# A change to a kernel

A Trainium2 kernel in raw Bass. Each change is traced through the code before it is run; then its result is given, and at the end why.

## The inputs

From the reference program:

~~~python
D_MODEL = 1024
BATCH = 1
SEQ = 512
DEPTH = 2
N_A = (DEPTH + 1) // 2
N_B = DEPTH - N_A
GLA_HEADS = 4
QK_DIM = D_MODEL // 2
V_DIM = D_MODEL
DK = QK_DIM // GLA_HEADS
DV = V_DIM // GLA_HEADS
GATE_RANK = 16
GATE_NORMALIZER = 16.0
CHUNK = 64
A_IN_DIM = 2 * QK_DIM + V_DIM + GATE_RANK + V_DIM
SB_HEADS = 16
SB_HEAD_DIM = D_MODEL // SB_HEADS
SB_DIM = SB_HEADS * SB_HEAD_DIM
Q_BLOCK = 128
N_GROUPS = 4
EXPERTS_PER_GROUP = 4
N_EXPERTS = N_GROUPS * EXPERTS_PER_GROUP
TOP_K = 2
D_EXPERT = D_MODEL // 2
RMS_EPS = 1e-6
kernel_name = "yoco_gla_stickbreaking_hmoe"
_drawn_inputs = setup_inputs
def setup_inputs(seed: int = 0) -> dict:
    key = jax.random.key(seed)
    ks = iter(jax.random.split(key, 32))
    f32 = jnp.float32
    def nrm(shape, scale):
        return jax.random.normal(next(ks), shape, f32) * scale
    def gain(shape):
        return 1.0 + 0.01 * jax.random.normal(next(ks), shape, f32)
    D = D_MODEL
    return {
        "x": jax.random.normal(next(ks), (BATCH, SEQ, D), f32),
        "a_norm": gain((N_A, D)),
        "a_w_in": nrm((N_A, D, A_IN_DIM), D ** -0.5),
        "a_w_gk2": nrm((N_A, GATE_RANK, QK_DIM), GATE_RANK ** -0.5),
        "a_b_gk2": nrm((N_A, QK_DIM), 0.01),
        "a_o_norm": gain((N_A, DV)),
        "a_w_out": nrm((N_A, V_DIM, D), V_DIM ** -0.5),
        "kv_norm": gain((D,)),
        "w_kv": nrm((D, 2 * SB_DIM), D ** -0.5),
        "b_norm": gain((N_B, D)),
        "b_w_q": nrm((N_B, D, SB_DIM), D ** -0.5),
        "b_w_out": nrm((N_B, SB_DIM, D), SB_DIM ** -0.5),
        "m_norm": gain((DEPTH, D)),
        "m_w_group": nrm((DEPTH, D, N_GROUPS), D ** -0.5),
        "m_b_group": nrm((DEPTH, N_GROUPS), 0.01),
        "m_w_expert": nrm((DEPTH, D, N_EXPERTS), D ** -0.5),
        "m_b_expert": nrm((DEPTH, N_EXPERTS), 0.01),
        "m_w_gate": nrm((DEPTH, N_EXPERTS, D, D_EXPERT), D ** -0.5),
        "m_w_up": nrm((DEPTH, N_EXPERTS, D, D_EXPERT), D ** -0.5),
        "m_w_down": nrm((DEPTH, N_EXPERTS, D_EXPERT, D), D_EXPERT ** -0.5),
        "final_norm": gain((D,)),
    }
def setup_inputs(seed=0):
    import zlib
    import numpy as np
    out = dict(_drawn_inputs(seed))
    spreads = {}
    factors = {'a_b_gk2': 3.748,
     'kv_norm': 4.57,
     'b_norm': 7.94,
     'm_b_group': 2.79,
     'm_b_expert': 3.998,
     'final_norm': 5.898}
    for name, (base, spread) in spreads.items():
        noise = np.random.default_rng([zlib.crc32(name.encode()), seed]).standard_normal(out[name].shape)
        drawn = base * np.exp(spread * noise) if base else spread * noise
        out[name] = __import__('jax').numpy.asarray(drawn.astype(out[name].dtype))
    for name, factor in factors.items():
        out[name] = (out[name] * factor).astype(out[name].dtype)
    return out
~~~

## The kernel

This version passes the check below. Parts that the changes do not touch are left out, as marked.

~~~python
from contextlib import ExitStack
import concourse.bass as bass
import numpy as np
from concourse import mybir
F32 = mybir.dt.float32
F32R = mybir.dt.float32r
BF16 = mybir.dt.bfloat16
I32 = mybir.dt.int32
U32 = mybir.dt.uint32
ALU = mybir.AluOpType
ACT = mybir.ActivationFunctionType
AX = mybir.AxisListType
P = 128
D = 1024
T = 512
NT = T // P
KT = D // P
# ... lines 18 to 24 left out
NCH = T // CHUNK
SH, SD = 16, 64
PAIRS = SH // 2
ZW = [T - P * i for i in range(NT)]
ZA, ZB, ZG = slice(0, 2 * T), slice(2 * T, 3 * T), slice(3 * T, 5 * T)
ZPARTS = [ZA, ZB, ZG]
ZC = 5 * T // 2
# ... lines 32 to 35 left out
CAP = 96
# ... lines 37 to 42 left out
STEPS_OVER = (T - 1) // CAP
XG = 4
STEPS = 4
BK = 4
BN = 512
# ... lines 48 to 62 left out
def trunk(nc, x, a_norm, a_w_in, a_w_gk2, a_b_gk2, a_o_norm, a_w_out, kv_norm, w_kv, b_norm, b_w_q,
          b_w_out, m_norm, m_w_group, m_b_group, m_w_expert, m_b_expert, m_w_gate, m_w_up, m_w_down,
          final_norm, out):
    with ExitStack() as ctx:
# ... lines 67 to 70 left out
        rows = nc.dram_tensor("normed_rows", [T, D], F32).ap()
# ... lines 72 to 76 left out
        xn = sb("xn", [P, NT, D])
        with nc.sbuf_tensor("xT_f", [P, 4, BW], F32) as xT_f:
            pass
        xT_hi = sb("xT_hi", [P, KT, T], F32R)
        xT_lo = sb("xT_lo", [P, KT, T], F32R)
# ... lines 82 to 92 left out
        with nc.sbuf_tensor("pad_r", [P, 14336 + DV], F32R) as pad_r:
# ... lines 94 to 96 left out
        pad = sb("pad", [P, 14336 + DV])
# ... lines 98 to 101 left out
        before = sb("before", [P, P], BF16)
# ... lines 103 to 122 left out
        over = sb("over", [1, MAX_OVER + 1], I32)
        def region(start, width):
            return pad[:, start:start + width]
        raw_slots = [raw[:, s, :] for s in range(RAW)]
        hi_slots, lo_slots = ([w[:, s, :] for s in range(SPLIT)] for w in (w_hi, w_lo))
        pair_slots = [t[:, 2 * n:2 * n + 2, :] for t in (raw, w_f, xT_f) for n in range(2)]
        pair_slots.append(xn[:, :, :].rearrange("p (b i) n -> p b (i n)", b=2))
        for layer in range(LAYERS):
            hi_slots.append(pad_r[:, 4096 * layer:4096 * layer + BW])
            lo_slots.append(pad_r[:, 4096 * layer + BW:4096 * layer + 2 * BW])
        qT = region(0, 2048).rearrange("p (h t) -> p h t", h=GH)
        kT = region(2048, 2048).rearrange("p (h t) -> p h t", h=GH)
        kinv = region(4096, 2048).rearrange("p (h t) -> p h t", h=GH)
        gate = region(6144, 2048).rearrange("p (h t) -> p h t", h=GH)
        lrT = pad[0:RANK, 4096:4096 + T]
        wgk2 = pad[0:RANK, 4096 + T:4096 + 2 * T]
        v = region(8192, 4096).rearrange("p (i n) -> p i n", i=NT)
        states = [region(n, 1024).rearrange("p (h e) -> p h e", h=GH) for n in (12288, 13312, 2048, 3072)]
        reset = region(12288, T)
        onorm = region(14336, DV)
        sg = raw[:, 2:4, :].rearrange("p s n -> p (s n)").rearrange("p (i n) -> p i n", i=NT)
        cum = xn[:, 0:2, :].rearrange("p a (b t) -> p (a b) t", b=2)
        kT1 = region(0, 4096).rearrange("p (q t) -> p q t", q=KT)
        qT1 = region(4096, 4096).rearrange("p (q t) -> p q t", q=KT)
# ... lines 147 to 152 stand in the diff
        xg = pad[0:CAP, 3072:3072 + D]
        sil2, hid2, y2 = region(4096, 3 * P), region(4608, 3 * P), region(5120, 6 * P)
        xe = [s_f[:, ZC * n:ZC * n + KT * CAP].rearrange("p (k c) -> p k c", k=KT) for n in range(2)]
        he = [s_f[:, n:n + BK * CAP].rearrange("p (k c) -> p k c", k=BK) for n in (ZC + KT * CAP, KT * CAP)]
        sil = pad[0:CAP, 4096:4096 + F]
        hid = pad[0:CAP, 4608:4608 + F]
        y_sb = pad[0:CAP, 8192:8192 + D]
        over_raw = region(9728, BW)
        last_rows = pad[0:CAP, 11776:11776 + T]
        ht_over = [pad_r[:, 12288 + n * BK * CAP:12288 + (n + 1) * BK * CAP].rearrange("p (k c) -> p k c", k=BK) for n in (0, 1)]
        y_rows = [xn[:, i, :] for i in range(NT)] + [region(D * i, D) for i in range(NT)]
        rstd_row = region(12800, T)
        xg_hi, xg_lo = (t[:, 0:KT * CAP].rearrange("p (k c) -> p k c", k=KT) for t in (s_hi, s_lo))
        lr_hi, lr_lo = (t[:, 0:KT * RANK].rearrange("p (k c) -> p k c", k=KT) for t in (s_hi, s_lo))
        diag = region(13312 + P, NT * P).rearrange("p (i t) -> p i t", i=NT)
        gain_rows = pad[0:5 * KT, 13312:13312 + P]
        free = [6144]
        def scratch(*shape):
            n = int(np.prod(shape))
            free[0] += n
            t = region(free[0] - n, n)
# ... lines 174 to 176 left out
        lg = region(13312, NT * NR).rearrange("p (i e) -> p i e", i=NT)
        beats = region(13312 + NT * NR, 4 * NT * NR)
# ... lines 179 to 199 left out
        hT = [region(9216 + D * n, D) for n in range(2)]
# ... lines 201 to 214 left out
        A = sems("gains_loaded small_loaded hi_done act_chain ssq_done rs_first xT_hi_done panel_out lr_hi_done first_hi bc_out "
                 "gate_ln gate_exp ktok_out half_squared o_squared xn_scaled router_exp z_exp z_ln "
                 "weights_done oT_hi_done hT_out router_loaded rows_stored")
        V = sems("lo_done first_lo dve_chain gains_out qk_out lr_ready ms_ready diag_ready xn_ready xT_lo_done h_half gates_in "
                 "gate_abs gate_cum q_dec k_inv gate_toend k_toend att_out state_done og_ready r_ready hT_half "
                 "group_diff second_diff sel_ready places_ready tokens_ready quads_ready pos_ready last_list combined rstd_ready z_abs L_done L_lo_done oT_lo_done")
        M = sems("gains_tr bc_done blk_used xT_tr lr_done gates_done ktok_tr att_done upd_done inter_done out_half hT_tr logits_done "
                 "ranks_done lists_done last_tr last_done z_half za_done zb_done zg_done sums_done av_done")
        G = sems("consts pool_chain masked sg_ready L_hi_done La_lo_done gain_loaded zeroed over_ended")
# ... lines 224 to 226 left out
        E = expert_sems("first", "x_loaded1 x_loaded2 x_loaded3 x_in h_in")
# ... lines 228 to 237 left out
        ve, se, te, ge = nc.vector, nc.scalar, nc.tensor, nc.gpsimd
# ... lines 239 to 289 left out
        LAST = 4 + E_BLOCKS * (NE - 2)
        Y_STORES = 2
        def out_banks(j, half):
            return ps[:, 4 + 2 * (j % 2) + half, :]
        def h_halves(layer, j, half):
            return 2 * NT * layer + 2 * j + half + 1
        def by_group(t):
            return t.rearrange("p (g c) -> p g c", g=GROUPS)
        def out_halves(layer, j, half):
            at = 2 * half + j if layer == 0 and j < 2 else 2 * j + half
            return 2 * (NT - 1) * layer + at + 1
        def panel_banks(p):
            return slice(4 * (p % 2), 4 * (p % 2) + 4)
        def z_of(q, part):
            first = (0, 1024, 2560)[2 * q % 3] if part == 0 else 2048 if part == 1 else (0, 1024, 2560)[(2 * q + 1) % 3]
            return psf[:, first:first + (T if part == 1 else 2 * T)]
        def block_of(part, r, i):
            first = {0: T * r, 1: T * r, 2: 2 * P * r, 3: T * r + 3 * P}[i]
            return slice(first, first + ZW[i])
# ... lines 309 to 314 stand in the diff
            return psf[:, 2048 + 1024 * (i % 2):3072 + 1024 * (i % 2)]
        COMBINE = [(i, k) for i in range(NT) for k in range(2)]
        BY_PE = (1, 2, 3)
        def added(layer, i, k):
            ends = [2 if t in BY_PE else 3 for t in range(NT)]
            return sum(ends) * layer + sum(ends[:i]) + (min(k, 1) if i in BY_PE else k) + 1
        def last_banks(layer, i):
            first = D * i if layer else D * min(i, 1)
            return psf[:, first:first + D]
        XT = [0, NT, None, 2 * NT]
        def tile_banks(turn, i):
            first = D * (i % 2) + (0 if turn == 1 else 2048)
            return psf[:, first:first + D]
        def tile_of(t, i):
            return t[:, :, P * i:P * (i + 1)]
        def wait_h(eng, event, i):
            if event == 0:
                eng.wait_ge(x_loaded[i], 16)
            else:
                eng.wait_ge(V["combined"], added(event // 2 - 1, i, 2))
        def over_loop(eng, layer, tile):
# ... lines 336 to 343 left out
        def _(sp):
# ... lines 345 to 406 left out
            for i in range(NT):
# ... lines 408 to 411 left out
                sp.dma_start(out[0, i * P:(i + 1) * P, :], xn[:, i, :]).then_inc(out_stored, 16)
            sp.wait_ge(out_stored, 16 * NT)
        @block.scalar
        def _(act):
            def split(c):
                act.wait_ge(*raw_of(c))
                if used_before_split(c):
                    act.wait_ge(M["blk_used"], used_before_split(c))
                hi, raw_block = hi_slots[split_slot(c)], raw_slots[raw_slot(c)]
                if gain_of(c) is None:
                    se.copy(hi, raw_block).then_inc(A["hi_done"], 1)
                    return
                for kk in range(BK):
                    n, cols = KT * gain_of(c) + BK * (c % 2) + kk, slice(BN * kk, BN * (kk + 1))
                    ins = se.activation(hi[:, cols], raw_block[:, cols], ACT.Copy, scale=gainT[:, n:n + 1])
                    if c == 0 and kk < BK - 1:
                        ins.then_inc(A["first_hi"], 1)
                ins.then_inc(A["hi_done"], 1)
# ... lines 430 to 443 left out
            def rsqrt_first(first, last):
                norms[0] += 1
                act.wait_ge(V["ms_ready"], norms[0])
                se.activation(y1[:, first:last], ms[:, first:last], ACT.Ln).then_inc(A["act_chain"], 1)
                act.wait_ge(A["act_chain"], norms[0])
                se.activation(y0[:, first:last], y1[:, first:last], ACT.Exp, scale=-0.5).then_inc(A["rs_first"], 1)
            def out_tiles(layer):
                def squares(j, first, last, n):
                    act.wait_ge(V["h_half"], h_halves(layer, j, last // BN - 1))
                    se.activation(xn[:, j, first:last], h[:, j, first:last], ACT.Square,
# ... lines 454 to 459 left out
                def rows_out(j):
                    act.dma_start(rows[j * P:(j + 1) * P, :], xn[:, j, :]).then_inc(A["rows_stored"], 16)
# ... lines 462 to 474 left out
                se.activation(xn[:, j, :], xn[:, j, :], ACT.Copy, scale=rstd[:, j:NT]).then_inc(A["xn_scaled"], 1)
# ... lines 476 to 478 left out
                se.activation(gd, gd, ACT.Exp).then_inc(A["router_exp"], 1)
                act.wait_ge(V["second_diff"], layer + 1)
                se.activation(ex, dd, ACT.Exp).then_inc(A["router_exp"], 1)
            def squares_of(event, i):
                wait_h(act, event, i)
                junk = {0: xn[:, i, :], 2: y_rows[2 * i], 4: region(4096 + D * i, D)}[event]
                se.activation(junk, h[:, i, :], ACT.Square, accum_out=ss[:, i:i + 1]).then_inc(A["ssq_done"], 1)
            def norm_squares(event, first=0, last=NT):
                for i in range(first, last):
                    squares_of(event, i)
                rsqrt_first(first, last)
# ... lines 490 to 492 left out
            def rstd_row_out(event):
                act.wait_ge(M["bc_done"], event // 2 + 1)
                se.activation(rstd_row, ps[:, 6, :], ACT.Copy, scale=-1.0).then_inc(A["bc_out"], 1)
            def panel_out_tokens(p, last_block, dst, func=ACT.Copy):
                act.wait_ge(M["blk_used"], last_block + 1)
                for i in range(NT):
                    ins = se.activation(dst[:, i, :], ps[:, 4 * (p % 2) + i, :], func, scale=rstd[:, i:i + 1])
# ... lines 500 to 519 left out
            se.activation(cum, cum, ACT.Exp, scale=-1.0).then_inc(A["gate_ln"], 1)
            act.wait_ge(A["gate_ln"], 1)
            se.activation(cum, cum, ACT.Ln, bias=1.0).then_inc(A["gate_ln"], 1)
            split(4)
            act.wait_ge(V["gate_cum"], GH)
            se.activation(gate, cum, ACT.Exp, scale=1.0 / GATE_NORM).then_inc(A["gate_exp"], 1)
            se.activation(kinv, cum, ACT.Exp, scale=-1.0 / GATE_NORM).then_inc(A["gate_exp"], 1)
            split(5)
            act.wait_ge(V["gate_toend"], 1)
            se.activation(gate, gate, ACT.Exp, scale=1.0 / GATE_NORM).then_inc(A["gate_exp"], 1)
# ... lines 530 to 542 left out
            def o_squares(i):
                act.wait_ge(M["inter_done"], 2 * i + 1)
                o = o_of(i)
                if i < NT - 1:
                    se.copy(xn[:, i, :], o)
# ... lines 548 to 587 left out
            def y_out_of_parts(i, used, g=0, stored=None):
                act.wait_ge(M["blk_used"], number(used, g))
                if stored is not None:
# ... lines 591 to 594 left out
            def experts(layer):
# ... lines 596 to 628 left out
                if layer + 1 < LAYERS:
                    split((layer + 1) * L_BLOCKS)
                    split((layer + 1) * L_BLOCKS + 1)
                act.wait_ge(M["blk_used"], B + NE * E_BLOCKS)
                act.wait_ge(G["over_ended"], layer + 1)
                y_out(E, I + NE - 1)
                act.wait_ge(E["y_stored"], 16 * Y_STORES * (NE - 1) * (layer + 1))
            out_tiles(0)
            experts(0)
            B = L_BLOCKS
            se.preload_act_table_set(LN_EXP)
            split(B + 2)
            for i in range(NT):
                tile_hi(3, i)
                squares_of(2, i)
            rsqrt_first(0, NT)
            rstd_row_out(2)
            split(B + 3)
            panel_out_tokens(8, B + 1, v[:, :, 0:BN])
# ... lines 648 to 661 stand in the diff
                act.wait_ge(M["sums_done"], 3 * q + (2, 1, 3)[part])
                se.activation(wt[:, ZPARTS[part]], z_of(q, part), ACT.Exp).then_inc(A["weights_done"], 1)
            def oT_hi(q):
                act.wait_ge(M["av_done"], q + 1)
                se.copy(xT_hi[:, q, :], ps[:, 7, :]).then_inc(A["oT_hi_done"], 1)
# ... lines 667 to 672 stand in the diff
                    z_exp(q + 1, 0)
                    z_ln(q + 1, 0)
                weights(q, 1)
                weights(q, 0)
                if q:
                    oT_hi(q - 1)
                weights(q, 2)
                if more:
                    for part in (1, 2):
                        z_exp(q + 1, part)
                        z_ln(q + 1, part)
            oT_hi(PAIRS - 1)
            split(B + 14)
            split(B + 15)
            out_tiles(1)
            experts(1)
            se.preload_act_table_set(LN_EXP)
            norm_squares(4, 0, 2)
            norm_squares(4, 2, NT)
            act.wait_ge(V["rstd_ready"], LAYERS + 2)
            act.wait_ge(V["xn_ready"], NT * LAYERS + 2)
            se.activation(xn[:, 2, :], xn[:, 2, :], ACT.Copy, scale=rstd[:, 2:3]).then_inc(A["xn_scaled"], 1)
        @block.vector
        def _(dve):
            link = Chain(dve, V["dve_chain"])
            def split(c):
                if c:
                    dve.wait_ge(A["hi_done"], splits(c))
                lo, hi, raw_block = lo_slots[split_slot(c)], hi_slots[split_slot(c)], raw_slots[raw_slot(c)]
                if gain_of(c) is None:
                    ve.tensor_tensor(lo, raw_block, hi, ALU.subtract).then_inc(V["lo_done"], 1)
                    return
                for kk in range(BK):
                    n, cols = KT * gain_of(c) + BK * (c % 2) + kk, slice(BN * kk, BN * (kk + 1))
                    if c == 0:
                        dve.wait_ge(*((A["first_hi"], kk + 1) if kk < BK - 1 else (A["hi_done"], 1)))
                    ins = ve.scalar_tensor_tensor(lo[:, cols], raw_block[:, cols], gainT[:, n:n + 1], hi[:, cols],
                                                  ALU.mult, ALU.subtract)
                    if c == 0 and kk < BK - 1:
                        ins.then_inc(V["first_lo"], 1)
                ins.then_inc(V["lo_done"], 1)
            norms = [0]
            def refine(first, last, final=0):
                norms[0] += 1
                dve.wait_ge(A["rs_first"], norms[0])
                a, b, m, o = (t[:, first:last] for t in (y0, y1, ms, rstd))
# ... lines 719 to 726 left out
            def mean_square(event, first, last):
                dve.wait_ge(A["ssq_done"], NT * (event // 2) + last)
                ve.tensor_scalar(ms[:, first:last], ss[:, first:last], 1.0 / D, EPS, ALU.mult, ALU.add).then_inc(V["ms_ready"], 1)
# ... lines 730 to 735 left out
            def normed(use, tiles=range(NT)):
                dve.wait_ge(G["gain_loaded"], 16 * (use + 1))
                for i in tiles:
                    ve.scalar_tensor_tensor(xn[:, i, :], h[:, i, :], rstd[:, i:i + 1], gain[:, :],
                                            ALU.mult, ALU.mult).then_inc(V["xn_ready"], 1)
            def tile_lo(turn, i):
                dve.wait_ge(A["xT_hi_done"], XT[turn] + i + 1)
                ve.tensor_tensor(tile_of(xT_lo, i), tile_banks(turn, i).rearrange("p (k t) -> p k t", k=KT), tile_of(xT_hi, i),
                                 ALU.subtract).then_inc(V["xT_lo_done"], 1)
            def panel_out_features(p, last_block, dst, scale=1.0):
                dve.wait_ge(M["blk_used"], last_block + 1)
                dve.wait_ge(A["bc_out"], 1 if p < 8 else 2)
                ve.scalar_tensor_tensor(dst, ps[:, panel_banks(p), :], scale,
                                        rstd_row.unsqueeze(1).broadcast_to([P, NT, T]),
                                        ALU.mult, ALU.mult).then_inc(V["qk_out"], 1)
# ... lines 751 to 755 left out
            def out_tiles(layer):
# ... lines 757 to 769 left out
                def times_gain(half):
                    cols = slice(half * BN, (half + 1) * BN)
                    return ve.tensor_tensor(xn[:, j, cols], h[:, j, cols], gain[:, cols], ALU.mult)
# ... lines 773 to 807 left out
            ve.tensor_tensor(lr_lo, lr_raw[:, :, :], lr_hi, ALU.subtract).then_inc(V["lr_ready"], 1)
# ... lines 809 to 823 left out
            link(ve.scalar_tensor_tensor(gate, gate, 0.0, cum, ALU.min, ALU.subtract))
# ... lines 825 to 827 left out
            panel_out_features(2, 3, qT, DK ** -0.5)
            dve.wait_ge(A["gate_exp"], 1)
            dve.wait_ge(V["qk_out"], 1)
# ... lines 831 to 836 left out
            ve.tensor_tensor(gate_c, cum_c[:, :, CHUNK - 1:CHUNK].broadcast_to([P, GH * NCH, CHUNK]), cum_c,
                             ALU.subtract).then_inc(V["gate_toend"], 1)
# ... lines 839 to 841 left out
            panel_out_features(3, 5, kT)
            dve.wait_ge(V["qk_out"], 2)
# ... lines 844 to 875 left out
            def gated(i):
                refine(GH * i, GH * (i + 1))
                dve.wait_ge(G["sg_ready"], 1)
                for j in range(GH):
                    o = xn[:, i, DV * j:DV * (j + 1)]
# ... lines 881 to 905 left out
            def x_lo(S, i):
                for f in (0, 1):
                    dve.wait_ge(S["x_hi"], 2 * i + (f + 1))
                    ve.tensor_tensor(xg_lo[:, 4 * f:4 * f + 4, :],
                                     ps[:, 4 + f, 0:4 * CAP].rearrange("p (k c) -> p k c", k=4),
                                     xg_hi[:, 4 * f:4 * f + 4, :], ALU.subtract).then_inc(S["x_lo"], 1)
# ... lines 912 to 940 left out
            def h_lo(S, i, out, hi):
                dve.wait_ge(S["h_hi"], i + 1)
                ve.tensor_tensor(out, ps[:, 6, 0:BK * CAP].rearrange("p (k c) -> p k c", k=BK), hi,
                                 ALU.subtract).then_inc(S["h_lo"], 1)
            def experts(layer):
# ... lines 946 to 949 left out
                def step(i, s, turn, n, between=lambda: None, behind=lambda: None):
                    if s is not None:
# ... lines 952 to 968 left out
                def tile(j):
                    dve.wait_ge(S["turn"], j + 1)
                    x_lo(S, j)
                    for b in range(6):
                        dve.wait_ge(W["hi"], 6 * j + (b + 1))
                        ve.tensor_tensor(lo_slots[b % SPLIT], over_raw, hi_slots[b % SPLIT],
                                         ALU.subtract).then_inc(W["lo"], 1)
# ... lines 976 to 988 left out
            def tokens_in(bank, first, width):
                link(ve.tensor_copy(token_f[:, 0:width], ps[0:CAP, bank, width:2 * width]))
                tt(token[:, first:first + width], ps[0:CAP, bank, 0:width], token_f[:, 0:width], ALU.add).then_inc(V["tokens_ready"], 1)
# ... lines 992 to 996 left out
            def router(layer):
# ... lines 998 to 1005 left out
                link(tt(margin, row_sum, col_sum, ALU.subtract))
# ... lines 1007 to 1029 left out
                tt(gd, lg[:, :, 0:NG], over4(gm, NG), ALU.subtract).then_inc(V["group_diff"], 1)
                link(red(m12.rearrange("p k i -> p (k i)"), mm, AX.X, ALU.add))
                tt(dd, m12[:, 1, :], m12[:, 0, :], ALU.subtract).then_inc(V["second_diff"], 1)
                dve.wait_ge(M["lists_done"], 3 * layer + 1)
                tokens_in(4, 0, NE)
            def overflow_places(layer):
# ... lines 1036 to 1046 left out
                link(tt(ovbase, ovend, ovn, ALU.subtract),
# ... lines 1048 to 1052 left out
                link(stt(base_k, base_k, float(NE - 1), e_k, ALU.add, ALU.subtract))
# ... lines 1054 to 1102 left out
            combine(0, 0)
            combine(0, 1, (0, 1))
            tile_lo(3, 0)
            combine(0, 1, (2,))
            combine(0, 2)
            tile_lo(3, 1)
            combine(0, 3)
            for i in (2, 3):
                tile_lo(3, i)
            split(B + 2)
            norm_scale(2)
            diagonals()
            for n in range(3, 8):
                split(B + n)
            panel_out_features(10, B + 5, kT1[:, 0:4, :])
            split(B + 8)
            split(B + 9)
            panel_out_features(11, B + 7, kT1[:, 4:8, :])
            split(B + 10)
# ... lines 1122 to 1141 stand in the diff
            def late_parts(q):
                z_abs(q, 1)
# ... lines 1144 to 1153 stand in the diff
                    z_abs(q + 1, 0)
                log_om(q, 2)
                L_lo_part(q, 2)
                if q + 1 < PAIRS:
                    log_om(q + 1, 0)
                if q:
                    oT_lo(q - 1)
                if q + 1 < PAIRS:
                    late_parts(q + 1)
            oT_lo(PAIRS - 1)
            split(B + 14)
            split(B + 15)
            out_tiles(1)
            router(1)
            experts(1)
            def final_rows(i, factor=True):
                if factor:
                    normed(2, [i])
                else:
                    ve.tensor_tensor(xn[:, i, :], h[:, i, :], gain[:, :], ALU.mult).then_inc(V["xn_ready"], 1)
# ... lines 1174 to 1187 left out
        def _(pe):
# ... lines 1189 to 1205 left out
            def dense_first(p, c, turn, event, first, between, between_half, behind=lambda i: None):
# ... lines 1207 to 1213 left out
                    for kk in range(BK):
                        k, s = BK * n + kk, split_slot(c + n)
                        if by_quarters:
                            pe.wait_ge(*((V["first_lo"], kk + 1) if kk < BK - 1 else (V["lo_done"], 1)))
                        part, wide = slice(P * j, P * (j + 1)), slice(BN * kk, BN * (kk + 1))
                        ins = three(ps[:, 4 * (p % 2) + j, :], xT_hi[:, k, part], xT_lo[:, k, part],
                                    hi_slots[s][:, wide], lo_slots[s][:, wide], start=k == 0, stop=k == KT - 1)
                    if j == NT - 1:
                        ins.then_inc(M["blk_used"], 1)
                transposed_tile(turn, event, 0)
                first()
                for j in range(NT):
                    if j == NT - 1:
                        pe.wait_ge(V["xT_lo_done"], XT[turn] + NT)
                        between()
                    half(j, 0)
                    if j < NT - 1:
                        transposed_tile(turn, event, j + 1)
                        behind(j + 1)
# ... lines 1233 to 1240 stand in the diff
                        for j in range(4):
                            part = slice(P * j, P * (j + 1))
                            wide = slice(BN * kk, BN * (kk + 1))
                            cols = slice(BN * kk + P * j, BN * kk + P * (j + 1))
                            o = ps[:, 4 * (p % 2) + j, :]
                            s = split_slot(c + n)
                            if feature_major:
                                ops = hi_slots[s][:, cols], lo_slots[s][:, cols], xT_hi[:, k, :], xT_lo[:, k, :]
                            else:
                                ops = xT_hi[:, k, part], xT_lo[:, k, part], hi_slots[s][:, wide], lo_slots[s][:, wide]
                            ins = three(o, *ops, start=k == 0, stop=k == KT - 1)
                    ins.then_inc(M["blk_used"], 1)
            def gains_transposed():
                pe.wait_ge(A["gains_loaded"], 16 * 5)
                te.transpose(ps[:, 7, 0:5 * KT], gain_rows, ident[0:5 * KT, 0:5 * KT]).then_inc(M["gains_tr"], 1)
            pe.wait_ge(G["consts"], 1)
            def gate_input(k):
                if k == 0:
                    pe.wait_ge(V["lr_ready"], 2)
# ... lines 1260 to 1266 left out
            def token_factors():
                pe.wait_ge(G["consts"], 2)
# ... lines 1269 to 1275 left out
            dense(2, 2, True)
            pe.wait_ge(V["gates_in"], GH)
            dense(3, 4, True)
            pe.wait_ge(V["qk_out"], 1)
            dense(4, 6, False)
            pe.wait_ge(V["qk_out"], 2)
            dense(5, 8, False)
            pe.wait_ge(A["panel_out"], 2)
            dense(6, 10, False)
# ... lines 1285 to 1316 left out
            def within(i):
                if i == 0:
                    pe.wait_ge(V["att_out"], NT + 1)
                pe.wait_ge(G["masked"], 2 * i + 2)
# ... lines 1321 to 1335 left out
            def og_transposed(i):
# ... lines 1337 to 1339 left out
                for k in range(KT):
                    ins = te.transpose(tile_banks(1, i)[:, P * k:P * (k + 1)], xn[:, i, P * k:P * (k + 1)], ident[:, :])
# ... lines 1342 to 1461 left out
            def experts(layer):
# ... lines 1463 to 1472 left out
                def up(i, p, m, g=0, reuse=True):
# ... lines 1474 to 1476 left out
                    for kind in (0, 1):
                        for n in (0, 1):
# ... lines 1479 to 1483 left out
                            def w_block(k, parts, part):
                                first = BN * (k % BK)
                                return w[:, :, first + BN // parts * part:first + BN // parts * (part + 1)]
# ... lines 1487 to 1489 left out
                def down(i, p, m, g=0):
# ... lines 1491 to 1497 left out
                    def w_block(k, parts, part):
                        first = D * (k % 2) + D // parts * part
                        return w[:, k // 2, first:first + D // parts]
# ... lines 1501 to 1503 left out
                def down_by_token(i, p):
# ... lines 1505 to 1508 left out
                    for k in range(BK):
                        for n in range(2):
                            first = D * (k % 2) + BN * n
                            ins = te.matmul(ps[0:CAP, 2 + n, :], he[1][:, k, :], w[:, k // 2, first:first + BN],
# ... lines 1513 to 1591 left out
                for j in range(NT):
                    ins = te.matmul(o, ones_b[:, :], sel_b[:, j, :], start=j == 0, stop=j == NT - 1)
                ins.then_inc(M["ranks_done"], 1)
                kept_warm(1)
                lists(2 * layer + 1, 4, NE)
            out_proj(0)
            router(0)
            experts(0)
            B = L_BLOCKS
            def last_behind(i):
                if i + 1 < NT:
                    last_to_tokens(0, (i + 1,))
            last_to_tokens(0, (0, 1))
            dense_first(8, B, 3, 2, lambda: None, lambda: None, lambda: rstd_row_sums(2), last_behind)
            pe.wait_ge(A["bc_out"], 2)
            dense(9, B + 2, False)
            pe.wait_ge(A["panel_out"], 5)
            dense(10, B + 4, True)
            pe.wait_ge(A["panel_out"], 6)
# ... lines 1611 to 1618 stand in the diff
                return te.matmul(z_of(q, part)[:, a + first:a + min(last, ZW[i])], kT1[rows, q, P * i:P * (i + 1)],
                                 qT1[rows, q, P * i + first:min(P * i + last, T)], start=start, stop=True,
                                 skip_group_check=True)
            def mask(q, i, r):
                a = block_of(PART_OF[i], r, i).start
                return te.matmul(z_of(q, PART_OF[i])[:, a:a + P], ident_b[:, :], neg_mask[:, :], start=False, stop=True,
                                 skip_group_check=True)
            def early_scores(q):
                if q >= 2:
                    pe.wait_ge(A["weights_done"], 3 * (q - 2) + 3)
                score(q, 0, 1)
                score(q, 1, 1)
                score(q, 0, 3, start=False)
                score(q, 1, 3, start=False)
                for i in (1, 3):
                    for r in range(2):
                        ins = mask(q, i, r)
                ins.then_inc(M["za_done"], 1)
            def late_scores(q):
                if q:
                    pe.wait_ge(A["weights_done"], 3 * (q - 1) + 2)
                score(q, 0, 2).then_inc(M["z_half"], 1)
                score(q, 1, 0, 0, 2 * P)
                score(q, 0, 0, 0, 2 * P)
                pe.wait_ge(M["z_half"], q + 1)
                score(q, 1, 2, start=False)
                score(q, 0, 0, 2 * P, T, start=False)
                score(q, 1, 0, 2 * P, T, start=False)
                mask(q, 2, 0)
                mask(q, 2, 1).then_inc(M["zb_done"], 1)
                mask(q, 0, 0)
                mask(q, 0, 1).then_inc(M["zg_done"], 1)
            def add_sums(q, i, j):
                for r in range(2):
                    o = z_of(q, PART_OF[i])[:, block_of(PART_OF[i], r, i)][:, P * (j - i):ZW[i]]
                    for t in (L_hi, L_lo):
                        ins = te.matmul(o, (neg_tri if i == j else neg_one)[:, :],
# ... lines 1656 to 1665 stand in the diff
                add_sums(q, 1, 2).then_inc(M["sums_done"], 1)
                pe.wait_ge(V["L_done"], unit(q, 2))
                for j in (1, 3, 2):
                    add_sums(q, 0, j)
                pe.wait_ge(V["L_lo_done"], 2 * q + 2)
                add_sums(q, 0, 0).then_inc(M["sums_done"], 1)
            def values(q):
                pe.wait_ge(A["weights_done"], 3 * q + 3)
                if q:
                    pe.wait_ge(V["oT_lo_done"], q)
                for j in range(NT):
                    for r in range(2):
                        at = ZPARTS[PART_OF[j]].start + block_of(PART_OF[j], r, j).start
# ... lines 1679 to 1691 stand in the diff
                if q + 2 < PAIRS:
                    early_scores(q + 2)
            out_proj(1)
            router(1)
            experts(1)
            last_to_tokens(1, range(NT))
        @block.gpsimd
        def _(pool):
            link = Chain(pool, G["pool_chain"])
            gains = [m_norm[0], m_norm[1], final_norm]
            def load_gain(use):
                if use:
                    pool.wait_ge(V["xn_ready"], NT * use)
                pool.dma_start(gain[:, :], gains[use].partition_broadcast(P)).then_inc(G["gain_loaded"], 16)
            def select(dst, src, op, fill, step, channel, base=0):
                return ge.affine_select(out=dst, in_=src, compare_op=op, fill=fill, base=base,
                                        pattern=[[step, dst.shape[-1]]], channel_multiplier=channel)
            link(ge.memset(ident[:, :], 0.0))
            select(ident[:, :], ident[:, :], ALU.not_equal, 1.0, -1, 1).then_inc(G["consts"], 1)
            ge.memset(neg_one[:, :].bitcast(F32), -1.0)
            ge.memset(zeros[:, :], 0.0)
            for t, val in ((ident_b, 0.0), (neg_mask, 0.0), (before, 1.0), (ones_b, 1.0), (one16, 1.0)):
                ge.memset(t[:, :], val)
            ge.memset(neg_tri[:, :].bitcast(F32), -1.0)
            ge.memset(parity[:, :], 0.0)
            link(ge.memset(reset, 1.0))
            link(ge.memset(parity[0:SD, 0:1], 1.0))
            link(ge.memset(parity[SD:P, 1:2], 1.0))
# ... lines 1720 to 1723 left out
            ge.memset(reset.rearrange("p (c t) -> p c t", t=CHUNK)[:, :, 0:1], 0.0)
            for t, step, base, channel in ((place[:, 0, :], -1, 0, 0), (place[:, 1, :], -1, 1, 0), (caps[:, :], CAP, CAP, 0),
                                           (index[:, :], 1, 0, 0), (token_id[:, 0, :], 0, 0, 1),
                                           (token_id[:, 1, 0:NT], P, 0, 0), (token_id[:, 1, NT:2 * NT], P, 0, 0)):
                last = ge.iota(t, pattern=[[step, t.shape[-1]]], base=base, channel_multiplier=channel,
                               allow_small_or_imprecise_dtypes=True)
            last.then_inc(G["consts"], 1)
# ... lines 1731 to 1733 left out
            with pool.Fori(0, MAX_OVER + 1) as i:
                pool.dma_start(table[bass.ds((i + NE - 1) * CAP, CAP), :].rearrange("p (r n) -> p r n", n=256),
                               zero_row).then_inc(G["zeroed"], 16)
            for i in range(NT):
                pool.wait_ge(V["att_out"], i + 1 + i // 2)
                att = kinv[:, i, :].rearrange("p (a q) -> p a q", q=P)
                ge.affine_select(out=att, in_=att, compare_op=ALU.is_ge, fill=0.0, base=0,
                                 pattern=[[0, GH], [1, P]], channel_multiplier=-1).then_inc(G["masked"], 1)
                pool.wait_ge(G["masked"], 2 * i + 1)
                ge.memset(att[0:CHUNK, :, CHUNK:P], 0.0).then_inc(G["masked"], 1)
            pool.wait_ge(A["panel_out"], 4)
            sg3 = sg.rearrange("p i (j e) -> p (i j) e", e=DV)
            ge.tensor_tensor(sg3, sg3, onorm.unsqueeze(1).broadcast_to([P, NT * GH, DV]), ALU.mult).then_inc(G["sg_ready"], 1)
            def experts(layer):
# ... lines 1748 to 1756 left out
                def column_copy(S, tile, slot):
                    ge.tensor_copy(token_now[:, slot:slot + 1], token[:, bass.ds(tile, 1)]).then_inc(S["column"], 1)
# ... lines 1759 to 1773 left out
                for i in range(1, NE):
# ... lines 1775 to 1777 left out
                    first = (i - 1) * CAP
                    pool.dma_start(table[bass.ds(first, HALF), :].rearrange("t (n c) -> n t c", n=2),
                                   y2[:, 0:D // 2]).then_inc(E["y_stored"], 16)
                    pool.dma_start(table[bass.ds(first + HALF, REST), :].rearrange("t (n c) -> n t c", n=4),
                                   y2[:, D // 2:D - 2 * P]).then_inc(E["y_stored"], 16)
                pool.wait_ge(E["x_in"], I + NE)
                pool.wait_ge(G["zeroed"], 16 * (MAX_OVER + 1))
                S = O[layer]
                def tile(j):
                    column_copy(S, j + NE, 0)
                    pool.wait_ge(S["column"], j + 1)
                    pool.sem_inc(S["column_seen"], 1)
                    gather(S, token_now[:, 0:1])
                    pool.wait_ge(S["y_out"], j + 1)
                    pool.sem_inc(S["out_seen"], 1)
                    store(S, (j + NE) * CAP)
                    pool.wait_ge(S["y_stored"], 16 * j + 16)
                    pool.sem_inc(S["turn"], 1)
                pool.sem_inc(S["turn"], 1)
                over_loop(pool, layer, tile)
                pool.sem_inc(G["over_ended"], 1)
                pool.wait_ge(E["y_stored"], 16 * Y_STORES * (NE - 1) * (layer + 1))
                for n, (i, k) in enumerate(COMBINE):
                    pool.indirect_dma_start(out=y_rows[n], out_offset=None, in_=table,
                                            in_offset=bass.IndirectOffsetOnAxis(ap=pos[:, k, i:i + 1], axis=0)).then_inc(E[f"x_loaded{i}"], 16)
            experts(0)
            def L_hi_part(q, part):
                pool.wait_ge(V["L_done"], unit(q, part))
# ... lines 1806 to 1815 stand in the diff
                L_hi_part(q, 0)
                La_lo_part(q)
                L_hi_part(q, 1)
            L_hi_part(PAIRS - 1, 2)
            pool.wait_ge(V["L_lo_done"], 2 * PAIRS)
            load_gain(1)
            experts(1)
_INS = ["x", "a_norm", "a_w_in", "a_w_gk2", "a_b_gk2", "a_o_norm", "a_w_out", "kv_norm", "w_kv", "b_norm",
        "b_w_q", "b_w_out", "m_norm", "m_w_group", "m_b_group", "m_w_expert", "m_b_expert", "m_w_gate",
        "m_w_up", "m_w_down", "final_norm"]
def kernel(**inputs):
    import numpy as np
    import concourse.bacc as bacc
    from concourse.bass_utils import run_bass_kernel_spmd
    nc = bacc.Bacc("TRN2", target_bir_lowering=False, num_devices=1)
    arrays, args = {}, []
    for name in _INS:
        a = np.ascontiguousarray(inputs[name])
        arrays[f"in_{name}"] = a
        args.append(nc.dram_tensor(f"in_{name}", a.shape, mybir.dt.from_np(a.dtype), kind="ExternalInput").ap())
    args.append(nc.dram_tensor("out_h", [1, T, D], F32, kind="ExternalOutput").ap())
    trunk(nc, *args)
    return run_bass_kernel_spmd(nc, [arrays], core_ids=[0]).results[0]["out_h"]
~~~

## The check

Each version is built for the chip and then run in the instruction-level simulator with its race detector on. The run must end, and the outputs must be finite and agree with the reference within bounds. A version can fail by a data race, a semaphore race, a deadlock, NaN or inf, wrong values, a read of memory that it has not written, or a refusal by the build. The simulator fills memory that was never written with NaN and refuses most reads of bytes that still belong to an earlier tile.

## Change 1, to the kernel above

~~~diff
--- before.py
+++ after.py
@@ -147,6 +147,7 @@
         rawf = raw[:, 0:2, :].rearrange("p s n -> p (s n)")
         wt = rawf[:, 0:5 * T]
         zt = [rawf[:, 5 * T:7 * T], rawf[:, 7 * T:8 * T], gain[:, :]]
+        zt_first = region(12288 + 2 * T, 2 * T)
         L_hi = [pad_r[:, 12288:12288 + 4 * T], s_hi[:, 0:T], xn_r[:, 4 * T:6 * T]]
         L_lo = [xn_r[:, 0:4 * T], s_lo[:, 0:T], xn_r[:, 6 * T:8 * T]]
         xq = region(0, XG * 3 * P * 2).rearrange("p (b n) -> p b n", b=XG)
@@ -309,6 +310,8 @@
         PART_OF = [2, 0, 1, 0]
         def unit(q, part):
             return 3 * q + part + 1
+        def zt_of(q, part):
+            return zt_first if (q, part) == (0, 0) else zt[part]
         def L_of(t, q, part):
             return t[0][:, 2 * T * (q % 2):2 * T * (q % 2) + 2 * T] if part == 0 else t[part]
         def o_of(i):
@@ -648,14 +651,14 @@
             split(B + 4)
             split(B + 5)
             panel_out_tokens(9, B + 3, v[:, :, BN:2 * BN])
-            for n in range(6, 14):
+            for n in range(6, 13):
                 split(B + n)
             def z_exp(q, part):
                 act.wait_ge(V["z_abs"], unit(q, part))
-                se.activation(zt[part], zt[part], ACT.Exp, scale=-1.0).then_inc(A["z_exp"], 1)
+                se.activation(zt_of(q, part), zt_of(q, part), ACT.Exp, scale=-1.0).then_inc(A["z_exp"], 1)
             def z_ln(q, part):
                 act.wait_ge(A["z_exp"], unit(q, part))
-                se.activation(zt[part], zt[part], ACT.Ln, bias=1.0).then_inc(A["z_ln"], 1)
+                se.activation(zt_of(q, part), zt_of(q, part), ACT.Ln, bias=1.0).then_inc(A["z_ln"], 1)
             def weights(q, part):
                 if part == 1 and q:
                     act.wait_ge(M["av_done"], q)
@@ -667,6 +670,8 @@
             for part in range(3):
                 z_exp(0, part)
                 z_ln(0, part)
+                if part == 0:
+                    split(B + 13)
             for q in range(PAIRS):
                 more = q + 1 < PAIRS
                 if more:
@@ -1122,20 +1127,18 @@
             split(B + 11)
             panel_out_features(12, B + 9, qT1[:, 0:4, :], SD ** -0.5)
             split(B + 12)
-            panel_out_features(13, B + 11, qT1[:, 4:8, :], SD ** -0.5)
-            split(B + 13)
             def z_abs(q, part):
                 dve.wait_ge(M[("za_done", "zb_done", "zg_done")[part]], q + 1)
                 if q:
                     dve.wait_ge(*((G["La_lo_done"], q), (V["L_lo_done"], 2 * q - 1), (V["L_lo_done"], 2 * q))[part])
-                ve.tensor_scalar(zt[part].bitcast(I32), z_of(q, part).bitcast(I32), 0x7FFFFFFF, None,
+                ve.tensor_scalar(zt_of(q, part).bitcast(I32), z_of(q, part).bitcast(I32), 0x7FFFFFFF, None,
                                  ALU.bitwise_and).then_inc(V["z_abs"], 1)
             def log_om(q, part):
                 dve.wait_ge(A["z_ln"], unit(q, part))
-                ve.scalar_tensor_tensor(zt[part], z_of(q, part), 0.0, zt[part], ALU.max, ALU.add).then_inc(V["L_done"], 1)
+                ve.scalar_tensor_tensor(zt_of(q, part), z_of(q, part), 0.0, zt_of(q, part), ALU.max, ALU.add).then_inc(V["L_done"], 1)
             def L_lo_part(q, part):
                 dve.wait_ge(G["L_hi_done"], unit(q, part))
-                ve.tensor_tensor(L_of(L_lo, q, part), zt[part], L_of(L_hi, q, part), ALU.subtract).then_inc(V["L_lo_done"], 1)
+                ve.tensor_tensor(L_of(L_lo, q, part), zt_of(q, part), L_of(L_hi, q, part), ALU.subtract).then_inc(V["L_lo_done"], 1)
             def oT_lo(q):
                 dve.wait_ge(A["oT_hi_done"], q + 1)
                 ve.tensor_tensor(xT_lo[:, q, :], ps[:, 7, :], xT_hi[:, q, :], ALU.subtract).then_inc(V["oT_lo_done"], 1)
@@ -1144,10 +1147,12 @@
                 z_abs(q, 2)
                 log_om(q, 1)
                 L_lo_part(q, 1)
+            z_abs(0, 0)
+            log_om(0, 0)
+            panel_out_features(13, B + 11, qT1[:, 4:8, :], SD ** -0.5)
+            split(B + 13)
             router_weights(1)
             dve.wait_ge(V["lo_done"], splits(B + 13))
-            z_abs(0, 0)
-            log_om(0, 0)
             late_parts(0)
             for q in range(PAIRS):
                 if q + 1 < PAIRS:
@@ -1233,8 +1238,10 @@
                     else:
                         between_half()
                     half(j, 1)
-            def dense(p, c, feature_major):
+            def dense(p, c, feature_major, middle=lambda: None):
                 for n in (0, 1):
+                    if n:
+                        middle()
                     pe.wait_ge(V["lo_done"], splits(c + n))
                     for kk in range(BK):
                         k = BK * n + kk
@@ -1611,8 +1618,6 @@
             dense(11, B + 6, True)
             pe.wait_ge(V["qk_out"], 3)
             dense(12, B + 8, True)
-            pe.wait_ge(V["qk_out"], 4)
-            dense(13, B + 10, True)
             def score(q, r, i, first=0, last=T, start=True):
                 rows, part = slice(SD * r, SD * (r + 1)), PART_OF[i]
                 a = block_of(part, r, i).start
@@ -1656,10 +1661,11 @@
                                         L_of(t, q, PART_OF[j])[:, block_of(PART_OF[j], r, j)],
                                         start=False, stop=True, skip_group_check=True)
                 return ins
-            def sums(q):
+            def early_sums(q):
                 pe.wait_ge(G["La_lo_done"], q + 1)
                 for i, j in ((1, 1), (3, 3), (1, 3)):
                     add_sums(q, i, j)
+            def late_sums(q):
                 pe.wait_ge(V["L_lo_done"], 2 * q + 1)
                 add_sums(q, 2, 2)
                 add_sums(q, 2, 3).then_inc(M["sums_done"], 1)
@@ -1679,13 +1685,19 @@
                         ins = te.matmul(ps[SD * r:SD * (r + 1), 7, P * j:T], v[:, j, P * q + SD * r:P * q + SD * (r + 1)],
                                         wt[:, at:at + ZW[j]], start=j == 0, stop=j == NT - 1, skip_group_check=True)
                 ins.then_inc(M["av_done"], 1)
-            pe.wait_ge(V["qk_out"], 5)
-            early_scores(0)
+            def first_scores():
+                pe.wait_ge(V["qk_out"], 5)
+                early_scores(0)
+            pe.wait_ge(V["qk_out"], 4)
+            dense(13, B + 10, True, first_scores)
+            early_sums(0)
             pe.wait_ge(V["qk_out"], 6)
             late_scores(0)
             early_scores(1)
             for q in range(PAIRS):
-                sums(q)
+                if q:
+                    early_sums(q)
+                late_sums(q)
                 if q + 1 < PAIRS:
                     late_scores(q + 1)
                 values(q)
@@ -1806,10 +1818,10 @@
                 pairs_done = q if part == 1 else q if part == 2 else q - 1
                 if pairs_done > 0:
                     pool.wait_ge(M["sums_done"], 3 * pairs_done)
-                ge.tensor_copy(L_of(L_hi, q, part), zt[part]).then_inc(G["L_hi_done"], 1)
+                ge.tensor_copy(L_of(L_hi, q, part), zt_of(q, part)).then_inc(G["L_hi_done"], 1)
             def La_lo_part(q):
                 pool.wait_ge(G["L_hi_done"], unit(q, 0))
-                ge.tensor_tensor(L_of(L_lo, q, 0), zt[0], L_of(L_hi, q, 0), ALU.subtract).then_inc(G["La_lo_done"], 1)
+                ge.tensor_tensor(L_of(L_lo, q, 0), zt_of(q, 0), L_of(L_hi, q, 0), ALU.subtract).then_inc(G["La_lo_done"], 1)
             for q in range(PAIRS):
                 if q:
                     L_hi_part(q - 1, 2)
~~~

### Trace

1. The diff, hunk by hunk.
- Hunk 1 adds `zt_first = region(12288 + 2 * T, 2 * T)`, which is pad columns 13312 to 14336.
- Hunk 2 adds `zt_of`, which returns `zt_first` for (0, 0) and `zt[part]` otherwise.
- Hunk 3 (ACT) stops the split run at B+12, and `z_exp` and `z_ln` work on `zt_of`.
- Hunk 4 (ACT) puts `split(B + 13)` after `z_exp(0, 0)` and `z_ln(0, 0)`.
- Hunk 5 (DVE) removes `panel_out_features(13, ...)` and `split(B + 13)` from their place and renames the operands in `z_abs`, `log_om` and `L_lo_part`.
- Hunk 6 (DVE) issues `z_abs(0, 0)`, `log_om(0, 0)`, then panel 13's output, `split(B + 13)` and `router_weights(1)`.
- Hunk 7 (PE) gives `dense` a `middle` hook between its two weight blocks.
- Hunk 8 (PE) removes the old `dense(13, ...)` with its wait for `qk_out` 4.
- Hunk 9 (PE) cuts `sums` into `early_sums` and `late_sums`.
- Hunk 10 (PE) runs `dense(13, B + 10, True, first_scores)`, then `early_sums(0)`, then the wait for `qk_out` 6 and the late scores.
- Hunk 11 (Pool) makes `L_hi_part` and `La_lo_part` read `zt_of`.

2. `zt_first`, its bytes. Columns 13312 to 14336 lie within the 14592 columns of `pad`. Other names there are `diag` (13440 to 13952), `gain_rows`, `lg` and `beats`, and the odd half of `L_hi[0]` (`pad_r` 13312 to 14336). The only `diag` user before this point is `rstd_row_sums(2)`. Its result feeds `rstd_row_out(2)`, which raises `bc_out` to 2, and DVE waited for that in panel 10. `lg` and `beats` belong to the router of layer 0 and later to layer 1's, which follows all pairs. The first access under the new name is DVE's write in `z_abs(0, 0)`, so no unwritten bytes are read.

3. Does `L_hi_part(1, 0)` overwrite `zt_first` while it is still read? Its target is `t[0][:, 1024:2048]`, exactly these columns. It waits for `L_done` 4. That increment comes from `log_om(1, 0)`, behind `z_abs(1, 0)`, whose wait is `G["La_lo_done"]` 1. `La_lo_part(0)` is therefore complete, and it had waited on `L_hi_done` 1. Both Pool readers are finished, and the line `(G["La_lo_done"], q)` closes this question.

4. PE banks with the hook. `early_scores(0)` writes `z_of(0, 0)`, columns 0 to 1024, which is banks 0 and 1. `dense(13, ...)` accumulates in `4 * (13 % 2) + j`, banks 4 to 7, so the groups left open over `middle` share no bank with the scores. Banks 0 to 3 held panel 12, and `first_scores` waits for `qk_out` 5. The increments in order are panels 2, 3, 10, 11, 12, 13, so 5 is panel 12, which also wrote `qT1[:, 0:4, :]` with pair 0's features. The bank reuse and the operand are both ordered.

5. `early_sums(0)` adds into banks 0 and 1 after `La_lo_done` 1. The DVE reads of those banks are in `z_abs(0, 0)` and `log_om(0, 0)`, and Pool's copy waits for `L_done` 1 after them. The order is transitive.

6. Cycle check. PE's `middle` waits for `qk_out` 5, and DVE issues that panel after `dense(12, ...)`, which PE has already issued. ACT waits for `z_abs` 1, and DVE raises it once `za_done` is 1. DVE's panel 13 needs `blk_used` B+12, which comes after the second half of dense 13; that half needs split B+11, done earlier. `early_sums(0)` waits on Pool, which depends only on `L_done` 1. No cycle is visible; `used_before_split` and the slot helpers are left out.

7. Moving the first log ahead of panel 13's output removes an implied order. Previously DVE finished `panel_out_features(13, ...)` before `z_abs(0, 0)` and `log_om(0, 0)`, so `L_done` 1 stood behind that output. What does Pool do on `L_done` 1? `L_hi_part(0, 0)` waits for `pool.wait_ge(V["L_done"], unit(q, part))` with unit 1. `pairs_done` is q - 1 = -1, so the `sums_done` wait is skipped, and `ge.tensor_copy(L_of(L_hi, 0, 0), ...)` follows. The target is `pad_r[:, 12288:12288 + 4 * T]` restricted to columns 0 to 1024, which is 12288 to 13312.

8. Who else uses 12288 to 13312 at that time? `rstd_row = region(12800, T)` is 12800 to 13312, the upper half of that target. `pad_r` is opened and closed before `pad` of the same shape is made, and the kernel uses views of both as one area, as `pad_r[:, 4096 * layer:...]` and `region(...)` show. Lines 94 to 96 are left out, yet the equal shape and the scoped allocation give one base address.

9. Who reads `rstd_row` after `L_done` 1? `panel_out_features(13, B + 11, qT1[:, 4:8, :], ...)` does, through `rstd_row.unsqueeze(1).broadcast_to([P, NT, T])`. On DVE it now stands behind `log_om(0, 0)`. Its waits are `blk_used` B+12 and `bc_out` 2. Neither one holds Pool back, and Pool's copy has no wait on `qk_out` 6. The Trainium skill says engines run in parallel and synchronise only through semaphores, so DVE's read and Pool's write of columns 12800 to 13312 are unordered.

10. Is the overlap likely in time? After the hook PE still runs the second block of dense 13: 4 k-steps times 4 outputs, each through `three`, N = 512. Meanwhile DVE, ACT and Pool handle one [128, 1024] tile each. Pool's copy can well come before panel 13's read, which then takes log values in place of -rstd, and qT1 for pairs 4 to 7 is damaged. In either timing the pair lacks an edge.

11. Remaining places. `L_lo[0]` is written into `xn_r[:, 0:4T]` by `La_lo_part(0)`, possibly while dense 13 is still running; dense reads `xT_hi`, `xT_lo` and the split slots, not `xn`. ACT's `split(B + 13)` reads a raw slot, and `zt[1]` in raw is first written by `late_parts(0)`, behind the `lo_done` wait for B+13. The new operands are SBUF for Pool, which never touches PSUM here. `bitcast(I32)` of a float32 region is the same width.

12. Weighing. The build rules and the semaphores look sound. The one fault is Pool's write of `L_hi` for (0, 0) over `rstd_row` against DVE's later read for panel 13, unordered on every schedule. Wrong values would follow from the same fault, but the race detector should meet the race first. A data race is forecast.

Verdict before the run: it fails with a data race (chance of passing: 4 in 100).

### Result

The version failed with a data race.

~~~text
RaceCondition: Single-core race (core 0)
READ(pad) without proper synchronization with prior op WRITE(pad_r) which is Pool instruction #137, but this READ is only synchronized with Pool instructions through #52.
Prior Instruction I-7766 :  PL TensorCopy wait:S[L_done]>=1 out=[dt.float32r@pad_r_set+12288:[[14592, 128], [1, 1024]]] in=[dt.float32@pad_set+13312:[[14592, 128], [1, 1024]]]  update:S[L_hi_done]++1
Current Instruction I-2308 : DVE TensorScalarPtr wait:S[bc_out]>=2 out=[dt.float32@pad_set+6144:[[14592, 128], [1, 2048]]] in=[dt.float32@ps_set+2048:[[4096, 128], [1, 2048]], 0.125, dt.float32@pad_set+12800:[[14592, 128], [0, 4], [1, 512]]] op0=AluOpType.mult reverse0=False op1=AluOpType.mult reverse1=False apply_transpose=False is_tensor_scalar_addr=False is_scalar_tensor_tensor=True is_tensor_tensor_scan=False negate_second_output=False  update:S[qk_out]++1
~~~

## Trying a fix

Steps 7 to 9 found this fault. The message's Pool TensorCopy, which waits for `L_done` 1 and writes `pad_r` from 12288, is `L_hi_part(0, 0)`; the DVE read at 12800 is `rstd_row` in panel 13. Pool needs a wait for `qk_out` 6; no free place for either tensor is printed.

~~~diff
--- before.py
+++ after.py
@@ -1815,4 +1815,6 @@
             experts(0)
             def L_hi_part(q, part):
+                if q == 0 and part == 0:
+                    pool.wait_ge(V["qk_out"], 6)
                 pool.wait_ge(V["L_done"], unit(q, part))
                 pairs_done = q if part == 1 else q if part == 2 else q - 1
~~~

The sixth `qk_out` increment completes panel 13's output, the last read of `rstd_row`, so Pool's copy now follows it. No cycle arises: that output needs `dense(13, ...)`, whose hook needs only `qk_out` 5, and `early_sums(0)` stands behind both. The first scores and log keep their early place. Left-out code is the remaining risk: `router_weights(1)` now runs while `zt_first` is live, and the slot helpers behind the moved split are unseen. Chance of passing: 88 in 100.

The patched version passed the check.

The run confirms the missing edge and, in the simulator, no cycle; the patched version was not run on a chip. The patch cures the fault and gives up the overlap of Pool's copy with the second block of `dense(13, ...)`. Through `La_lo_done` 1, `early_sums(0)` now also stands behind panel 13's output. "no free place for either tensor is printed" is too strong: `xn[:, 0, :]`, the target of `La_lo_part(0)`, likely could hold `zt_first`, which would free 13312 to 14336 for the first `L_hi`.

## Why change 1 failed

The deciding rule, that engines order only through semaphores, is in the Trainium skill's architecture overview. Before the change, DVE issued panel 13's output ahead of `log_om(0, 0)`, so the increment that releases Pool's copy implied that `rstd_row` had been read. A chip could be harmed: the copy can land before that read, and `qT1` for pairs 4 to 7 is then scaled by `L_hi` values (not run).

The trace in hindsight. The forecast was right, and for the real cause. Steps 7 to 9 decided it and hold when recounted.

Step 2's "only `diag` user before this point" is too strong: DVE's `diagonals()` is issued earlier, and the `bc_out` 1 wait of panels 2 and 3 shows an earlier round of `rstd_row`. Both come before `bc_out` 2, so its conclusion stands. Step 2's list omits the `states` area at 13312, which lies under `zt_first`.

Step 8 rested on left-out lines for the shared base of `pad` and `pad_r`; the message, which sets a read of one against a write of the other, settles that. Step 10's timing is an estimate. Its "-rstd" is unsupported: `rstd_row_out` multiplies bank 6 by -1.0, but the lines that fill that bank are left out, and the matrix `neg_one` of -1 suggests that `rstd_row` holds +rstd. Step 6 left `used_before_split` and the slot helpers open; the patched version keeps the moved split and ends, which settles the deadlock doubt in the simulator.

To carry over. When an instruction that raises a semaphore is moved ahead of another on the same engine, list what the semaphore's waiters and the instructions behind them read and write on other engines, in columns. Check their writes against every operand of the instruction left behind, and their reads against its output, small broadcast rows and aliased tensors included; in PSUM check every access of theirs against every bank and quadrant that it touches, reads against reads too. Each overlap needs another wait that orders it, or another place for one of the tensors.
